# A change to a kernel

A Trainium2 kernel in Tile. Each change is traced through the code before it is run; then its result is given, and at the end why.

## The inputs

From the reference program:

~~~python
D_MODEL = 1024
BATCH = 1
SEQ = 1024
DEPTH = 1
GMLP_WIDTH = 512
GMLP_GROUPS = 8
GMLP_HEAD = GMLP_WIDTH // GMLP_GROUPS
CHUNK = 128
S5_WIDTH = 256
S5_GROUP_CH = 16
S5_GROUPS = S5_WIDTH // S5_GROUP_CH
S5_STATE = 64
P_TOTAL = 2 * GMLP_WIDTH + S5_WIDTH + 2 * D_MODEL
N_EXPERTS = 16
CAPACITY_FACTOR = 2
EXPERT_FF = 2048
EPS = 1e-6
HEAD_DIM = 128
HEADS_PER_GROUP = 4
DILATION_GROUPS = ((128, 1), (512, 4), (2048, 16))
N_GROUPS = 3
ATT_WIDTH = HEADS_PER_GROUP * HEAD_DIM
QKV_WIDTH = N_GROUPS * ATT_WIDTH
BAND_BLOCK = 128
LRU_WIDTH = D_MODEL
LRU_BLOCKS = 16
LRU_BLOCK_DIM = LRU_WIDTH // LRU_BLOCKS
CONV_WIDTH = 4
LRU_C = 8.0
N_BRANCHES = 2
NORM_EPS = 1e-6
NEG_INF = -1e30
SPLIT_SIZES = (QKV_WIDTH, QKV_WIDTH, QKV_WIDTH, ATT_WIDTH, LRU_WIDTH, LRU_WIDTH, N_BRANCHES * D_MODEL)
IN_WIDTH = 3 * QKV_WIDTH + ATT_WIDTH + 2 * LRU_WIDTH + N_BRANCHES * D_MODEL
_drawn_inputs = setup_inputs
def setup_inputs(seed=0):
    out = dict(first_inputs(seed))
    for name, value in second_inputs(seed + 1).items():
        if name != "x":
            out[name + "_2"] = value
    return out
def setup_inputs(seed=0):
    import zlib
    import numpy as np
    out = dict(_drawn_inputs(seed))
    spreads = {}
    factors = {'norm1_g': 3.227,
     'b_gate': 8.0,
     'gmlp_ln_g': 6.155,
     'gmlp_ln_b': 5.856,
     's5_lam_re': 200.0,
     's5_lam_im': 24.304,
     's5_log_dt': 79.424,
     's5_b_re': 149.784,
     's5_b_im': 140.304,
     's5_c_re': 172.504,
     's5_c_im': 107.4,
     's5_b_glu': 23.855,
     'norm2_g': 4.029,
     'final_g': 2.755,
     'b_mod_2': 4.299,
     'g_pre_2': 3.155,
     'conv_b_2': 6.723,
     'b_rg_2': 64.0,
     'b_ig_2': 64.0,
     'g_post_2': 11.455}
    for name, (base, spread) in spreads.items():
        noise = np.random.default_rng([zlib.crc32(name.encode()), seed]).standard_normal(out[name].shape)
        drawn = base * np.exp(spread * noise) if base else spread * noise
        out[name] = __import__('jax').numpy.asarray(drawn.astype(out[name].dtype))
    for name, factor in factors.items():
        out[name] = (out[name] * factor).astype(out[name].dtype)
    return out
~~~

## The kernel

This version passes the check below. Parts that the changes do not touch are left out, as marked.

~~~python
import math
import numpy as np
import concourse.bass as bass
import concourse.tile as tile
from concourse import mybir
from contextlib import ExitStack
F32 = mybir.dt.float32
FR = mybir.dt.float32r
BF = mybir.dt.bfloat16
I32 = mybir.dt.int32
AF = mybir.ActivationFunctionType
OP = mybir.AluOpType
# ... lines 13 to 26 left out
SMW = _lay([("ident", 128), ("anti", 128), ("ones", 128), ("g1", 8), ("bg", 16), ("bs", 8), ("bglu", 2),
            ("lre", 16), ("lim", 16), ("ldt", 16), ("dsk", 16), ("wr", 128), ("own", 16),
# ... lines 29 to 41 left out
def prep(inp):
# ... lines 43 to 53 left out
    def put(n, v):
        c, w = SM[n]
        sm[:v.shape[0], c:c + w] = v
    put("ident", np.eye(128, dtype=f))
    put("anti", np.eye(128, dtype=f)[::-1])
    put("ones", np.ones((128, 128), f))
    put("g1", a["norm1_g"][0].reshape(8, 128).T)
    put("bg", a["b_gate"][0].reshape(16, 128).T)
    put("bs", a["gmlp_b_s"][0].T)
    put("bglu", a["s5_b_glu"][0].reshape(2, 128).T)
    sp = lambda v: v.reshape(2, 8, 128).transpose(2, 0, 1).reshape(128, 16)
    put("lre", sp(a["s5_lam_re"][0]))
    put("lim", sp(a["s5_lam_im"][0]))
    put("ldt", sp(np.repeat(a["s5_log_dt"][0][:, :, None], 64, 2)))
    put("dsk", a["s5_d"][0].T)
    put("wr", a["w_router"][0].reshape(8, 128, 16).transpose(1, 0, 2).reshape(128, 128))
    put("g2c", a["norm2_g"][0].reshape(8, 128).T)
    colv = lambda v: v.reshape(-1, 128).T
    put("cT", colv(a["c_2"][0]))
    put("bsh", colv(a["b_mod_2"][0, :1024]))
    put("bsc", colv(a["b_mod_2"][0, 1024:2048]))
    put("gpre", colv(a["g_pre_2"][0]))
    put("fgc", colv(a["final_g"]))
# ... lines 77 to 90 left out
    put("own", (ee[:, None] == np.arange(16)[None, :]).astype(f))
# ... lines 92 to 131 left out
    o["wsT"] = np.ascontiguousarray(a["gmlp_w_s"][0].transpose(2, 0, 1)).reshape(128, 1024)
# ... lines 133 to 138 left out
class K:
    def __init__(s, tc, ins, ctx):
        s.tc, s.nc, s.i, s.ctx = tc, tc.nc, ins, ctx
        s.pp = ctx.enter_context(tc.tile_pool(name="pp", bufs=8, space=PSUM))
        s.dp = ctx.enter_context(tc.tile_pool(name="dp", bufs=1, space=DRAM))
        s.base = ctx.enter_context(tc.tile_pool(name="base", bufs=1))
        s.pool = s.base
# ... lines 146 to 161 left out
    def t(s, shape, tag, bufs=1, dt=F32, pool=None):
        return (pool or s.pool).tile(shape, dt, name=s.nm(tag), tag=tag, bufs=bufs)
    def g(s, tag, bufs=1, dt=F32, pool=None):
        return s.t([128, 1024], tag, bufs, dt, pool)
    NR, NH = 4, 3
    def a(s, dt=FR):
        return s.t([128, 1024], "A", 16, dt, s.base)
    MW = (1152, 1152, 1152, 1040, 1040, 1040)
    def m(s, q, n=1024, dt=F32):
        return s.t([128, s.MW[q]], f"m{q}", 1, dt, s.base)[:, :n]
    def wraw(s, n=1024):
        return s.t([128, n], "wr", s.NR, pool=s.base)
    def wload(s, src, eng=None):
        raw = s.wraw()
        (eng or s.nc.sync).dma_start(raw, src)
        return raw
    def split(s, raw, hi=None, lo=None, eng=None):
        if hi is None:
            hi = s.g("wh", s.NH, FR, s.base)
            lo = s.g("wl", s.NH, FR, s.base)
# ... lines 182 to 226 left out
    def expm1(s, x, n, new):
        v = s.nc.vector
        xc, k, r, p, e = (new(n) for _ in range(5))
        ki = new(n).bitcast(I32)
# ... lines 231 to 250 left out
class Pair:
    OPS = dict(P1="11", P2="12", P3="s4", P4="22", P5="s1", P6="s2", P7="s3")
    def __init__(s, k, srcs, places, part, done, new=None):
        s.k, s.o, s.part, s.done, s.t = k, places, part, done, None
        s.new = new or (lambda n: k.t([128, 1024 if n == "t12" else 512], n, 2 if n == "p1" else 1))
# ... lines 256 to 258 left out
    def sums(s, eng=None):
        eng = eng or s.k.nc.vector
        s.t = s.new("t12")
# ... lines 262 to 272 left out
    def D(s):
        k = s.k
        s.d = k.g("wh", k.NH, FR, k.base), k.g("wl", k.NH, FR, k.base)
        k.split(s.raw[0][:, 512:], s.d[0][:, :512], s.d[1][:, :512])
    def product(s, p, n, w, o, start):
        for kk in range(4):
# ... lines 279 to 282 left out
    def first(s):
# ... lines 284 to 286 left out
        s.p1 = s.new("p1")
# ... lines 288 to 291 left out
    def rest(s, after):
# ... lines 293 to 295 left out
        u2 = s.new("u2")
# ... lines 297 to 300 left out
        u5 = s.new("u5")
# ... lines 302 to 312 left out
class Mod:
    def __init__(s, k):
        s.k, s.n = k, 0
        c, nc = k.c, k.nc
        s.sc = k.t([128, 8], "msc", pool=k.base)
        nc.scalar.activation(s.sc, c("cT"), AF.Sigmoid)
        nc.vector.tensor_tensor(s.sc, s.sc, c("cT"), op=OP.mult)
        k.gs, k.sh = k.t([128, 8], "mgs", pool=k.base), k.t([128, 8], "msh", pool=k.base)
        k.gpd = k.dp.tile([128, 1024], F32, name="gpd", tag="gpd")
    def step(s, tag):
        k, nc = s.k, s.k.nc
        V = nc.vector
        th, kk = s.n // 8, s.n % 8
        s.n += 1
        raw = k.wload(k.i["w_mod"][kk * 128:(kk + 1) * 128, th * 1024:(th + 1) * 1024])
        if kk == 0:
            s.acc = k.g(tag)
            V.tensor_scalar(s.acc, raw, s.sc[:, 0:1], None, op0=OP.mult)
        else:
            V.scalar_tensor_tensor(s.acc, raw, s.sc[:, kk:kk + 1], s.acc, op0=OP.mult, op1=OP.add)
        if kk < 7:
            return
        c = k.c
        ones = c("ones")
        if th < 2:
            p = k.ps("pb")
            for m in range(8):
                k.mm(p[:, m:m + 1], s.acc[:, m * 128:(m + 1) * 128], ones[:, :1], True, True)
            if th == 0:
                V.tensor_tensor(k.sh, p[:, :8], c("bsh"), op=OP.add)
            else:
                V.tensor_tensor(k.gs, p[:, :8], c("bsc"), op=OP.add)
                V.scalar_tensor_tensor(k.gs, k.gs, 1.0, c("gpre"), op0=OP.add, op1=OP.mult)
                V.tensor_tensor(k.gs, k.gs, c("fgc"), op=OP.mult)
        else:
            gp, bg = k.wraw(), k.wraw()
            for t, n in ((gp, "gpost"), (bg, "bgate2")):
                a = k.i[n]
                nc.sync.dma_start(t, bass.AP(tensor=a.tensor, offset=a.offset, ap=[[0, 128], [1, 1024]]))
            for h in range(2):
                hs = slice(h * 512, h * 512 + 512)
                p = k.ps("pb")
                k.mm(p, ones, s.acc[:, hs], True, True)
                V.tensor_tensor(bg[:, hs], p, bg[:, hs], op=OP.add)
                V.tensor_tensor(gp[:, hs], gp[:, hs], bg[:, hs], op=OP.mult)
            nc.sync.dma_start(k.gpd, gp)
def block2(k, out, dbg=None):
    nc, i, c = k.nc, k.i, k.c
    V, S, SY, GP = nc.vector, nc.scalar, nc.sync, nc.gpsimd
# ... lines 362 to 364 left out
    halves = [slice(0, 512), slice(512, 1024)]
# ... lines 366 to 368 left out
    sq = k.t([128, SQW], "sq", pool=k.base)
# ... lines 370 to 376 left out
        SY.dma_start(t, bass.AP(tensor=a.tensor, offset=a.offset, ap=[[0, 128], [1, 1024]]))
    class Spill:
        def __init__(s, dst):
            s.dst = dst
        def one(s, h, p):
            st = k.t([128, 512], "st", 2)
            S.activation(st, p, AF.Copy)
            SY.dma_start(s.dst[:, halves[h]], st)
        def two(s, h, a, b):
            st = k.t([128, 512], "st", 2)
            V.tensor_tensor(st, a, b, op=ADD)
            SY.dma_start(s.dst[:, halves[h]], st)
    class Keep:
        def __init__(s, dst):
            s.dst = dst
        def one(s, h, p):
            S.activation(s.dst[:, halves[h]], p, AF.Copy)
        def two(s, h, a, b):
            V.tensor_tensor(s.dst[:, halves[h]], a, b, op=ADD)
    class Merge:
        def __init__(s, m, q):
            s.dst, s.gate = yd[m], k.m(q)
            SY.dma_start(s.gate, mgd[8 + m])
            S.activation(s.gate, s.gate, AF.Sigmoid)
        def one(s, h, p):
            st = k.t([128, 512], "st", 2)
            V.tensor_tensor(st, p, s.gate[:, halves[h]], op=MUL)
            SY.dma_start(s.dst[:, halves[h]], st)
        def two(s, h, a, b):
            st = k.t([128, 512], "st", 2)
            V.tensor_tensor(st, a, b, op=ADD)
            V.tensor_tensor(st, st, s.gate[:, halves[h]], op=MUL)
            SY.dma_start(s.dst[:, halves[h]], st)
    hgd = [dram(f"hgd{f}") for f in range(8)]
    hsd = {n: [dram(f"h{n}d{x}") for x in range(2)] for n in ("s1", "s2", "s3", "s4")}
# ... lines 412 to 416 left out
    col = dict(q=Q0, k=K0, v=V0)
    running, pending = [], []
    def tick():
        if running and next(running[0], running) is running:
# ... lines 421 to 441 left out
    def part(n, kk, of=ops):
        sl = slice((kk % 2) * 512, (kk % 2) * 512 + 512)
        return tuple(z[kk // 2][:, sl] for z in of[n])
    def pairs(n):
# ... lines 446 to 449 left out
        return Pair(k, [src for src, _ in cols[n]], [mk for _, mk in cols[n]], lambda x, kk: part(x, kk, ops if n < NI else gops), done)
    lam = cq("lam")
    z8 = lambda: k.t([128, 8], k.nm("sp"), pool=pq)
    ax, s_, s2, pz, mx = z8(), z8(), z8(), z8(), z8()
    m8, p4 = z8(), z8()
    def softplus():
        hold(V.scalar_tensor_tensor(ax, lam, -1.0, lam, op0=MUL, op1=OP.min), 3)
        z, _ = k.expm1(ax, 8, lambda n: z8())
        V.tensor_scalar(s2, z, 2.0, None, op0=ADD)
        V.reciprocal(s2, s2)
        V.tensor_tensor(s_, z, s2, op=MUL)
        V.tensor_tensor(s2, s_, s_, op=MUL)
        V.tensor_scalar(pz, s2, 1.0 / 19, None, op0=MUL)
        for n in (17, 15, 13, 11, 9, 7, 5, 3):
            V.scalar_tensor_tensor(pz, pz, 1.0 / n, s2, op0=ADD, op1=MUL)
# ... lines 465 to 469 left out
    def lru(f, u):
# ... lines 471 to 474 left out
        ws = [tuple(k.t([128, 128], n + q, 1, FR) for q in "hl") for n in ("wrg", "wig")]
        for raw, w in zip((uc, r), ws):
# ... lines 477 to 480 left out
        for j in (1, 2, 3):
            V.scalar_tensor_tensor(uc, u[:, 3 - j:1027 - j], cw[:, j:j + 1], uc, op0=MUL, op1=ADD)
            yield
        if "uc" in dbg:
            SY.dma_start(dbg["uc"][f * 128:(f + 1) * 128, :], uc)
        yield
        uh, ul = k.split(uc, k.m(4, 1024, FR), k.m(3, 1024, FR))
        yield
        P = []
        for wh, wl in ws:
            for hs in halves:
                P.append(k.ps("pb"))
                k.mm3(P[-1], wh, wl, uh[:, hs], ul[:, hs], True, True)
            if not P[2:]:
                yield
        ig, d = k.m(3), k.m(4)
        for p, (b, o, hs) in zip(P, ((b, o, hs) for b, o in (("brg", r), ("big", ig)) for hs in halves)):
            S.activation(o[:, hs], p, AF.Sigmoid, bias=cq(b)[:, fs])
        yield
# ... lines 500 to 503 left out
        yield
        S.activation(r, r, AF.Copy, scale=0.5, bias=0.5)
        V.scalar_tensor_tensor(d, t, 1.0, r, op0=ADD, op1=MUL)
        yield
        V.scalar_tensor_tensor(r, d, -2.0, r, op0=ADD, op1=MUL)
        S.activation(t, t, AF.Sqrt)
        yield
        V.tensor_scalar(d, r, -2.0, -1.0, op0=MUL, op1=ADD)
        yield
# ... lines 513 to 515 left out
        yield
        S.activation(sg, sg, AF.Silu)
        V.tensor_tensor(uc, uc, r, op=MUL)
        yield
# ... lines 520 to 522 left out
        yield
        V.tensor_tensor(r, r, sg, op=MUL)
        SY.dma_start(hgd[f], r)
    def sums():
        lo, hi = halves
        todo = None
        for x in range(5):
            if x < 4:
# ... lines 531 to 533 left out
                yield
            if todo:
                put, g_, r_, t_ = todo
                GP.tensor_tensor(t_[:, lo], g_[:, hi], r_[:, hi], op=ADD)
                put("s1", t_[:, lo])
                GP.tensor_tensor(g_[:, hi], g_[:, lo], g_[:, hi], op=SUB)
                put("s3", g_[:, hi])
                yield
                GP.tensor_tensor(t_[:, hi], t_[:, lo], g_[:, lo], op=SUB)
                put("s2", t_[:, hi])
                GP.tensor_tensor(r_[:, lo], r_[:, lo], t_[:, hi], op=SUB)
                put("s4", r_[:, lo])
                yield
            todo = (lambda n, z, x=x: SY.dma_start(hsd[n][x // 2][:, halves[x % 2]], z)), g, r, t
# ... lines 548 to 557 left out
    class Head:
# ... lines 559 to 567 left out
        def turn_v(s):
            s.v = k.m(3)
            for h in range(2):
# ... lines 571 to 573 left out
                S.activation(s.v[:, halves[h]], p, AF.Copy)
# ... lines 575 to 628 left out
    def attention():
# ... lines 630 to 633 left out
        yield
        yield
        for x in range(len(units) + 1):
# ... lines 637 to 644 left out
            yield
# ... lines 646 to 651 left out
            yield
# ... lines 653 to 658 left out
        for j in range(4):
            R = nxt
            yield
# ... lines 662 to 670 left out
            yield
# ... lines 672 to 678 left out
            for g in range(3):
                V.tensor_tensor(o3[g], o3[g], bc(w[:, g], 2, 128), op=MUL)
                yield
            V.tensor_tensor(o3[0], o3[0], o3[1], op=ADD)
            yield
# ... lines 684 to 686 left out
            yield
            for h, hs in enumerate(halves):
# ... lines 689 to 693 left out
    xs = [k.a(F32) for _ in range(8)]
    def room(n):
        z = [k.g("S", 12, FR) if n in ("s2", "s3", "s4") else k.a() for _ in range(4)]
# ... lines 697 to 705 left out
    y, yh, yl, oh = (k.g("S", 12, dt) for dt in (F32, FR, FR, FR))
# ... lines 707 to 710 left out
    for h, hs in enumerate(halves):
        S.activation(yh[:, hs], Dn[h], AF.Copy, scale=prob)
        V.scalar_tensor_tensor(yl[:, hs], Dn[h], prob, yh[:, hs], op0=MUL, op1=SUB)
    for h, hs in enumerate(halves):
# ... lines 715 to 717 left out
    p0, p1 = pairs(0), pairs(1)
    a2 = [k.g("S", 12) for _ in range(4)]
    for tt in range(4, 8):
        SY.dma_start(xs[tt], k.acc[rows(tt), :])
    F = [k.m(q) for q in range(4)]
# ... lines 723 to 749 left out
    va, vb = (k.t([128, 8], "sq1", 2) for _ in range(2))
    zs = []
    for t4 in range(4):
        for h, hs in enumerate(halves):
# ... lines 754 to 762 left out
    p0.A(GP)
# ... lines 764 to 766 left out
    p0.sums(GP)
    p1.sums(GP)
    a11 = [F[kk][:, :512] for kk in range(4)]
    a12 = [F[kk][:, 512:1024] for kk in range(4)]
    for kk in range(8):
        dst = (a11 + a12)[kk]
# ... lines 773 to 776 left out
    p0.B()
    hold(k.parts[1], 1)
    dg = norms(vb)
    p0.first()
    room("s1")
    room("s2")
    a21 = [z[:, :512] for z in a2]
    a22 = [z[:, 512:] for z in a2]
    s1 = [k.m(4 + kk // 2)[:, :1024] if kk % 2 == 0 else None for kk in range(4)]
    s1 = [s1[kk // 2 * 2][:, (kk % 2) * 512:(kk % 2) * 512 + 512] for kk in range(4)]
    for kk in range(4):
        turned(1, kk, a21[kk], dg)
        turned(1, kk + 4, a22[kk], dg)
        V.tensor_tensor(s1[kk], a21[kk], a22[kk], op=ADD)
        V.tensor_tensor(a21[kk], a11[kk], a21[kk], op=SUB)
        V.tensor_tensor(a11[kk], s1[kk], a11[kk], op=SUB)
        split("s2", kk, a11[kk])
        GP.tensor_tensor(a12[kk], a12[kk], a11[kk], op=SUB)
    p1.first()
    p0.second()
# ... lines 797 to 799 left out
    room("s3")
    p0.C()
    p0.D()
    for n, z in (("s1", s1), ("s3", a21), ("22", a22)):
        for kk in range(4):
            split(n, kk, z[kk])
    room("s4")
    for kk in range(4):
        x = split("s4", kk, a12[kk])
# ... lines 809 to 812 left out
    def gload(n):
        raws[n] = []
        for x in range(2):
# ... lines 816 to 821 left out
            for y, hs in enumerate(halves):
                SY.dma_start(z[:, hs], hgd[(4 if n[1] == "2" else 0) + 2 * x + y][:, halves[n[0] == "2"]])
    def gput(n, then=None):
        z = [k.g("S", 12, FR) if n in ("s2", "s3", "s4") else k.a() for _ in range(4)]
# ... lines 826 to 830 left out
    def gated(js):
        for j in js:
            o, g = k.m((4 + j) % 6), k.wraw()
# ... lines 834 to 841 left out
    late = {(NI - 1, 3): lambda: gput("11", "s1"), (NI - 1, 0): lambda: gput("s2", "s3"), (NI - 1, 1): lambda: gput("12", "s4"),
            (NI - 1, 2): lambda: gput("s1", "22"), (NI - 1, 4): lambda: gput("s3"), (NI, 3): lambda: gput("s4"), (NI, 0): lambda: gput("22"),
            (NP - 2, 0): lambda: gated((0, 1)), (NP - 1, 0): lambda: osplit((0, 1)), (NP - 1, 1): lambda: gated((2, 3)),
            (NP - 1, 2): lambda: osplit((2, 3))}
    pair = [p0, p1]
    for n in range(NP):
        if n > 1:
            if n == NI - 1:
                while running:
                    tick()
                for z in ("11", "s2", "12"):
                    gload(z)
            pair[n].first()
# ... lines 855 to 859 left out
        if n + 1 < NP and n:
            pair.append(pairs(n + 1))
        def after(x):
            if x == 3:
                if n > 1:
                    pair[n].second()
                    pair[n].D()
            elif n + 1 < NP:
                if n or x:
                    (pair[n + 1].A, pair[n + 1].B, pair[n + 1].C)[x]()
# ... lines 870 to 874 left out
        pair[n].rest(after)
# ... lines 876 to 881 left out
    B = lambda dt=FR: k.g("B", 16, dt)
    def fproj(w, nk, xh, xl):
        raw = k.wraw()
        n = nk * 128
        SY.dma_start(raw[:, :n], w)
        wh, wl = k.g("wh", k.NH, FR, k.base), k.g("wl", k.NH, FR, k.base)
        k.split(raw[:, :n], wh[:, :n], wl[:, :n])
        ps = []
        for hs in halves:
            p = k.ps("pa")
            for kk in range(nk):
                cs = slice(kk * 128, kk * 128 + 128)
                k.mm3(p, wh[:, cs], wl[:, cs], xh[kk][:, hs], xl[kk][:, hs], kk == 0, kk == nk - 1)
            ps.append(p)
        return ps
    oh, ol = zip(*O)
    M, wo = [], []
    for m in range(8):
# ... lines 900 to 904 left out
        for h, hs in enumerate(halves):
# ... lines 906 to 916 left out
    for tt in range(8):
# ... lines 918 to 923 left out
        for h, hs in enumerate(halves):
# ... lines 925 to 935 left out
        for h, hs in enumerate(halves):
# ... lines 937 to 940 left out
def block1(k, dbg=None):
    nc, i = k.nc, k.i
    V, S, PE, SY, GP = nc.vector, nc.scalar, nc.tensor, nc.sync, nc.gpsimd
# ... lines 944 to 951 left out
    k.pb = PB.__enter__()
    P1 = k.tc.tile_pool(name="P1", bufs=1)
    k.pool = P1.__enter__()
    w_in, xT = i["w_in"], i["xT"]
    ws_p, xh, xl = [], [], []
    for kk in range(8):
        raw = k.wload(xT[kk * 128:(kk + 1) * 128, :])
        if kk % 4 == 0:
            ws_p.append(k.split(k.wload(w_in[4, kk // 4])))
        h, l = k.a(), k.a()
        S.activation(h, raw, AF.Copy, scale=c("g1")[:, kk:kk + 1])
        V.scalar_tensor_tensor(l, raw, c("g1")[:, kk:kk + 1], h, op0=OP.mult, op1=OP.subtract)
        xh.append(h)
        xl.append(l)
    s5raw = k.g("s5raw")
    SY.dma_start(s5raw, i["s5"])
    pv = [k.split(k.wload(w_in[2, q])) for q in range(2)]
    ps_s = [k.ps("pb") for _ in range(4)]
    for kk in range(8):
        wh, wl = ws_p[kk // 4]
        for j in range(8):
            o = ps_s[j // 2][:, (j % 2) * 256:(j % 2) * 256 + 256]
            sl = slice(j, T, 8)
            cs = slice((kk % 4) * 256, (kk % 4) * 256 + 256)
            k.mm3(o, xh[kk][:, sl], xl[kk][:, sl], wh[:, cs], wl[:, cs], kk == 0 and j % 2 == 0, kk == 7)
    vs = [k.g("U", 4, pool=k.pb) for _ in range(4)]
    def project(c0, hc, pc=None, pair=False):
        pc = pc or [k.split(k.wload(w_in[c0 // 256 + hc, q])) for q in range(2)]
        for tt in range(8):
            if not pair or tt % 2 == 0:
                p = k.ps()
            o = p[:, tt % 2 * 256:tt % 2 * 256 + 256] if pair else p[:, :256]
            for kk in range(8):
                wh, wl = pc[kk // 4]
                cs = slice((kk % 4) * 256, (kk % 4) * 256 + 256)
                sl = slice(tt * 128, tt * 128 + 128)
                k.mm3(o, xh[kk][:, sl], xl[kk][:, sl], wh[:, cs], wl[:, cs], kk == 0, kk == 7)
            yield o, tt, vs[tt // 2][:, (tt % 2) * 512 + hc * 256:(tt % 2) * 512 + hc * 256 + 256]
    ssq = k.t([128, 8], "ssq")
    xpv = i["xp"].rearrange("(c j) d -> c j d", j=8)
    for j in range(8):
        xj = k.m(j % 4)
        SY.dma_start(xj, xpv[:, j, :])
        S.activation(k.m(4 + j % 2), xj, AF.Square, accum_out=ssq[:, j:j + 1])
    V.tensor_scalar(ssq, ssq, 1.0 / D, EPS, op0=OP.mult, op1=OP.add)
    r_p = k.rsqrt(ssq, 8, "rq")
    rd = k.m(4)
    V.tensor_tensor(rd.rearrange("p (c j) -> p c j", j=8), bc(ident, 2, 8), bc(r_p, 1, 128), op=OP.mult)
    r_bc = k.g("r_bc", pool=k.pb)
    for h in range(2):
        p = k.ps("pb")
        k.mm(p, ones, rd[:, h * 512:(h + 1) * 512], start=True, stop=True)
        S.activation(r_bc[:, h * 512:(h + 1) * 512], p, AF.Copy)
    r_t = k.t([128, 8], "r_t", pool=k.pb)
    V.tensor_tensor(rd.rearrange("p (n t) -> p n t", n=8), r_bc.rearrange("p (n t) -> p n t", n=8), bc(ident, 1, 8), op=OP.mult)
    V.tensor_reduce(r_t, rd.rearrange("p (n t) -> p n t", n=8), axis=AX.X, op=OP.add)
    ss = [k.g("s", 2) for _ in range(2)]
    for j in range(8):
        for hf in range(2):
            p = ps_s[j // 2][:, (j % 2) * 256 + hf * 128:(j % 2) * 256 + hf * 128 + 128].rearrange("p (g h) -> p g h", h=16)
            S.activation(ss[hf].rearrange("p (g j h) -> p g j h", g=8, j=8)[:, :, j, :], p, AF.Copy, scale=r_p[:, j:j + 1])
    v0 = list(project(512, 0, pv, True))
    pv = [k.split(k.wload(w_in[3, q])) for q in range(2)]
    if "s" in dbg:
        for hf in range(2):
            SY.dma_start(dbg["s"][:, hf * 1024:(hf + 1) * 1024], ss[hf])
    def put_v(o, tt, d):
        S.activation(d, o, AF.Gelu, scale=r_t[:, tt:tt + 1])
    def put_u(o, tt, d):
        t = k.t([128, 512], "gt", 2)[:, :256]
        S.activation(t, o, AF.Gelu, scale=r_t[:, tt:tt + 1])
        V.tensor_tensor(d, d, t, op=OP.mult)
    halves = [slice(0, 512), slice(512, 1024)]
    sd = {(n, kk): k.dp.tile([128, 1024], F32, name=f"{n}x{kk}", tag=f"{n}x{kk}") for n in ("s1", "s2", "s3", "s4") for kk in range(4)}
    def combine(kk):
        x = [k.wload(xT[f * 128:(f + 1) * 128, :]) for f in (kk, kk + 4)]
        for z, f in zip(x, (kk, kk + 4)):
            S.activation(z, z, AF.Copy, scale=c("g1")[:, f:f + 1])
        a11, a21, a12, s1 = (z[:, h] for z in x for h in halves)
        V.tensor_tensor(s1, a21, s1, op=OP.add)
# ... lines 1032 to 1039 stand in the diff
    def gate(m):
        wh, wl = k.split(k.wload(i["w_ing"][m, 0]))
        for nh in range(2):
            p = k.ps()
            gt = k.t([128, 512], "gt", 2)
            ns = slice(nh * 512, nh * 512 + 512)
            for kk in range(8):
                cs = slice(kk * 128, kk * 128 + 128)
                k.mm3(p, wh[:, cs], wl[:, cs], xh[kk][:, ns], xl[kk][:, ns], kk == 0, kk == 7)
            V.tensor_tensor(gt, p, r_bc[:, ns], op=OP.mult)
            S.activation(gt, gt, AF.Sigmoid, bias=c("bg")[:, m:m + 1])
            SY.dma_start(gd[m][:, ns], gt)
    def layernorm(n):
        v = vs[n // 2][:, (n % 2) * 512:(n % 2) * 512 + 512]
        st = k.t([128, 6], "bst", 2)
        ag = k.t([128, 2], "bag", 2)
        V.bn_stats(st, v)
        V.bn_aggr(ag, st)
        ve = k.t([128, 1], "bve", 2)
        V.tensor_scalar(ve, ag[:, 1:2], EPS, None, op0=OP.add)
        rs = k.rsqrt(ve, 1, "bn")
        V.tensor_scalar(v, v, ag[:, 0:1], rs, op0=OP.subtract, op1=OP.mult)
        V.tensor_tensor(v, v, ln[:, :512], op=OP.mult)
        V.tensor_tensor(v, v, ln[:, 512:], op=OP.add)
    def spatial(g):
        p = k.ps()
        vg = lambda q: vs[q].rearrange("p (n c) -> p n c", n=2)[:, :, g * 64:(g + 1) * 64]
        for q in range(4):
            k.mm(p[:, q * 128:(q + 1) * 128], wsT[:, g * 128:(g + 1) * 128], vg(q), start=True, stop=True)
        for q in range(4):
            S.activation(vg(q), p[:, q * 128:(q + 1) * 128].rearrange("p (n c) -> p n c", n=2), AF.Identity, bias=c("bs")[:, g:g + 1])
    gen = s5(k, s5raw, ss)
    next(gen)
    wsT, ln = k.g("wsT"), k.g("ln")
    for a in v0:
        put_v(*a)
    for a in project(512, 1, pv):
        put_v(*a)
    SY.dma_start(wsT, i["wsT"])
    for q, n in enumerate(("lng", "lnb")):
        a = i[n]
        SY.dma_start(ln[:, q * 512:(q + 1) * 512], bass.AP(tensor=a.tensor, offset=a.offset, ap=[[0, 128], [1, 512]]))
    next(gen)
    for m in range(4):
        gate(m)
        layernorm(2 * m)
        layernorm(2 * m + 1)
# ... lines 1087 to 1102 stand in the diff
    mod = Mod(k)
    class Gate:
        def __init__(s, m):
            s.m = m
        def put(s, h, gt, p):
# ... lines 1108 to 1129 stand in the diff
        f, h = {"11": (kk, 0), "12": (kk + 4, 0), "22": (kk + 4, 1), "s4": (kk, 1)}[n]
        return xh[f][:, halves[h]], xl[f][:, halves[h]]
    places = lambda m: [lambda: Gate(m), lambda: Gate(m + 1)]
    pairs = [None] * 16
    def pair(m):
        def new(n):
            if n == "u2":
                return pairs[m].p1
            if n == "p1":
# ... lines 1139 to 1168 stand in the diff
            SY.dma_start(dbg["y5"][hf * 128:(hf + 1) * 128, :], yT[hf])
    P1.__exit__(None, None, None)
    raw = k.wraw()
    SY.dma_start(raw[:, :SRW], i["sr"])
    S.activation(sr, raw[:, :SRW], AF.Copy)
    k.same, k.later, k.before, k.slots, k.cj = (sr[:, SR[n][0]:SR[n][0] + SR[n][1]] for n in ("same", "later", "before", "slots", "cj"))
    P2 = k.tc.tile_pool(name="P2", bufs=1)
    k.pool = P2.__enter__()
    yh, yl = [], []
    for hf in range(2):
        h, l = k.split(yT[hf], k.m(2 * hf, 1024, FR), k.m(2 * hf + 1, 1024, FR))
        yh.append(h)
        yl.append(l)
    wg = k.wraw()
    SY.dma_start(wg[:, :512], i["w_glu"][0, 0])
    wgh, wgl = k.g("wh", k.NH, FR, k.base), k.g("wl", k.NH, FR, k.base)
    k.split(wg[:, :512], wgh[:, :512], wgl[:, :512])
    bh, bl = [], []
    for m in range(2):
        sg = k.m(4 + m)
        for nh in range(2):
            p = k.ps()
            ns = slice(nh * 512, nh * 512 + 512)
            for kk in range(2):
                cs = slice(kk * 256 + m * 128, kk * 256 + m * 128 + 128)
                k.mm3(p, wgh[:, cs], wgl[:, cs], yh[kk][:, ns], yl[kk][:, ns], kk == 0, kk == 1)
            S.activation(sg[:, ns], p, AF.Sigmoid, bias=c("bglu")[:, m:m + 1])
        V.tensor_tensor(sg, sg, yT[m], op=OP.mult)
        if "br_b" in dbg:
            SY.dma_start(dbg["br_b"][m * 128:(m + 1) * 128, :], sg)
        h, l = k.split(sg, *((k.g("bb", 2, FR), k.g("bb", 2, FR)) if m == 0 else (k.g("r_bc", 1, FR, k.pb), k.g("yT", 2, FR, k.pb))))
        bh.append(h)
        bl.append(l)
    ah, al = [], []
    for m in range(4):
        h, l = k.g("ab", 8, FR), k.g("ab", 8, FR)
        for nh in range(2):
            p = k.ps("pb")
            for n in range(4 * nh, 4 * nh + 4):
                k.tr(p[:, (n % 4) * 128:(n % 4) * 128 + 128], vs[n // 2][:, (n % 2) * 512 + m * 128:(n % 2) * 512 + m * 128 + 128], ident)
            ns = slice(nh * 512, nh * 512 + 512)
            S.activation(h[:, ns], p, AF.Copy)
            V.tensor_tensor(l[:, ns], p, h[:, ns], op=OP.subtract)
        ah.append(h)
        al.append(l)
    mt = [[(k.a(), k.a()) for _ in range(2)] for _ in range(4)]
    for m in range(8):
        raw = k.wraw()
        SY.dma_start(raw[:, :768], i["w_ups"][m, 0])
        wh, wl = k.g("wh", k.NH, FR, k.base), k.g("wl", k.NH, FR, k.base)
        k.split(raw[:, :768], wh[:, :768], wl[:, :768])
        ga, gb = k.m(2 * (m % 2)), k.m(2 * (m % 2) + 1)
        SY.dma_start(ga, gd[m])
        SY.dma_start(gb, gd[8 + m])
        for nh in range(2):
            ns = slice(nh * 512, nh * 512 + 512)
            pa, pb = k.ps(), k.ps()
            for kk in range(4):
                cs = slice(kk * 128, kk * 128 + 128)
                k.mm3(pa, wh[:, cs], wl[:, cs], ah[kk][:, ns], al[kk][:, ns], kk == 0, kk == 3)
            for kk in range(2):
                cs = slice(512 + kk * 128, 512 + kk * 128 + 128)
                k.mm3(pb, wh[:, cs], wl[:, cs], bh[kk][:, ns], bl[kk][:, ns], kk == 0, kk == 1)
            V.tensor_tensor(ga[:, ns], pa, ga[:, ns], op=OP.mult)
            V.tensor_tensor(gb[:, ns], pb, gb[:, ns], op=OP.mult)
        V.tensor_tensor(ga, ga, gb, op=OP.add)
        if "merged" in dbg:
            SY.dma_start(dbg["merged"][m * 128:(m + 1) * 128, :], ga)
        for q in range(4):
            h, l = (z.rearrange("p (m j c) -> p m j c", m=4, j=2)[:, m % 4] for z in mt[q][m // 4])
            k.split(ga.rearrange("p (c j) -> p j c", j=8)[:, 2 * q:2 * q + 2, :], h, l)
    P2.__exit__(None, None, None)
    PB.__exit__(None, None, None)
    P3 = k.tc.tile_pool(name="P3", bufs=1)
    k.pool = P3.__enter__()
    wo = [k.split(k.wload(i["w_out"][q * 128:(q + 1) * 128, :]), *((k.g("wo", 12, FR), k.g("wo", 12, FR)) if q > 1 else ())) for q in range(8)]
    rt = Router(k)
    accv = k.acc.rearrange("(c j) d -> c j d", j=8)
    for j in range(8):
        xj = k.wload(xpv[:, j, :])
# ... lines 1249 to 1260 left out
        for _ in range(2 if j < 4 else 0):
            mod.step("ln")
# ... lines 1263 to 1265 left out
class Router:
    def __init__(s, k):
# ... lines 1268 to 1275 left out
        s.w = k.t([128, 128], "rw", pool=k.base)
        nc.vector.tensor_tensor(s.w.rearrange("p (k e) -> p k e", k=8), c("wr").rearrange("p (k e) -> p k e", k=8), bc(c("g2c"), 2, 16), op=OP.mult)
        s.P = k.t([128, 8, 16], "P", pool=k.base)
        s.rows = k.m(3)
        s.work = k.m(4)
    def tile(s, j, x1):
# ... lines 1282 to 1284 left out
        b = k.base
# ... lines 1286 to 1300 left out
        for kk in range(8):
# ... lines 1302 to 1334 left out
    def turned(s, b, c0, n):
# ... lines 1336 to 1339 left out
        t = k.t([128, 64], "rv", 2, pool=k.base)[:, :m]
# ... lines 1341 to 1371 left out
    def finish(s):
# ... lines 1373 to 1375 left out
        b = k.base
# ... lines 1377 to 1387 left out
        gt, ge, cnt = wk[:, :128], wb[:, :128], k.t([128, 2], "rcn", pool=b)
        V.tensor_scalar(gt, p[:, :128], tt, 0.0, op0=OP.is_gt, op1=OP.add, accum_out=cnt[:, 0:1])
# ... lines 1390 to 1404 left out
        V.scalar_tensor_tensor(sel, sel, 0.0, gt, op0=OP.add, op1=OP.add, accum_out=cnt[:, 1:2])
# ... lines 1406 to 1412 left out
        st = k.t([128, 128], "slotT", 1, BF, k.base)
        V.tensor_scalar(st, p[:, :128], -1.0, None, op0=OP.add)
        return st
def s5(k, raw, ss):
    nc, c = k.nc, k.c
    V, S, PE, SY = nc.vector, nc.scalar, nc.tensor, nc.sync
# ... lines 1419 to 1426 left out
    dt, _ = k.expm1(c("ldt"), 16, t16)
# ... lines 1428 to 1433 left out
    kk, r = t16(), t16()
    MAG = 12582912.0
    V.tensor_scalar(kk, th, 1.0 / (2 * math.pi), MAG, op0=MUL, op1=ADD)
    V.tensor_scalar(kk, kk, MAG, None, op0=SUB)
# ... lines 1438 to 1455 left out
    n2, wr, wi = t16(), t16(), t16()
# ... lines 1457 to 1465 left out
    cdiv(wr, mr, li, c("lre"), c("lim"), ADD)
# ... lines 1467 to 1488 left out
    tt(t2_, B[:, 0], W(wr), MUL)
    tt(t3_, B[:, 0], W(wi), MUL)
    tt(B[:, 0], t2_, t_, SUB)
    tt(t_, B[:, 1], W(wr), MUL)
    tt(B[:, 1], t3_, t_, ADD)
    def cmul(*many):
        for step in range(6):
            for (dr, di), (ar, ai), (br, bi), (t0, t1) in many:
                if step == 0:
                    tt(dr, ar, br, MUL)
                elif step == 1:
                    tt(t0, ai, bi, MUL)
                elif step == 2:
                    tt(di, ar, bi, MUL)
                elif step == 3:
                    tt(t1, ai, br, MUL)
                elif step == 4:
# ... lines 1506 to 1508 left out
    yT = k.yT = []
    for qd in range(4):
        yield
        p0 = 2 * qd
        def col(a):
            return a.rearrange("p (e q) -> p e q", e=2)[:, :, p0:p0 + 2]
# ... lines 1515 to 1517 left out
        bq = lambda v, r: v[:, r].rearrange("p (e q) h -> p e q h", e=2)[:, :, p0:p0 + 2]
# ... lines 1519 to 1540 left out
        ET = []
        for r in range(2):
            p = k.ps("pb", 4)
            for e in range(2):
                for q in range(2):
                    k.tr(p[:, (2 * e + q) * 128:(2 * e + q) * 128 + 128], BL[r][:, e, q].rearrange("p n h -> p (n h)"), ident)
            E = k.t([128, 516], f"s5E{r}")[:, :512]
            S.activation(E, p, AF.Copy)
            ET.append(E)
        dd = k.t([16, 4, 16], "s5D")
        tt(dd, bc(ident[:16, :16], 1, 4), bc(c("dsk")[:16, 4 * qd:4 * qd + 4], 2, 16), MUL)
        M = k.g("s5M")
        Mv = M.rearrange("p (e g n) -> p e g n", e=2, g=4)
        for e in range(2):
            KK = k.m(5)[:16, :960].rearrange("p (g n) -> p g n", g=4)
            nc.gpsimd.memset(KK[:, :, :112], 0.0)
            p = k.ps("pb", 4)
            for q in range(2):
                for r in range(2):
                    k.mm(p[:16, q * 256:(q + 1) * 256], BL[r][:, e, q, 7 - 7 * e, :], CB[r][:, e, q, :, :128], start=(r == 0), stop=(r == 1))
            S.activation(KK[:, :, 112:], p[:16, :].rearrange("p (g n) -> p g n", g=4), AF.Copy)
            if e == 0:
                tt(KK[:, :, 112:128], KK[:, :, 112:128], dd, ADD)
            for j in range(8):
                o = 16 * (j if e else 7 - j)
                SY.dma_start(Mv[16 * j:16 * j + 16, e], KK[:, :, o:o + 128])
        rot = k.g("s5rot")
        rv = [rot[:, r * 512:(r + 1) * 512].rearrange("p (e q c) -> p e q c", e=2, q=2) for r in range(2)]
        V.memset(rv[0][:, :, :, 0:1], 1.0)
        V.memset(rv[1][:, :, :, 0:1], 0.0)
        m = 1
        while m < 128:
            tv = [tm[:, r * 512:r * 512 + 4 * m].rearrange("p (e q c) -> p e q c", e=2, q=2) for r in range(2)]
            cmul(([v[:, :, :, m:2 * m] for v in rv], [v[:, :, :, :m] for v in rv], [bc(col(a), 3, m) for a in U[8 * m]], tv))
            m *= 2
        dk = bc(col(ea[:, 16:]), 3, 128)
        hf, g0 = qd // 2, 4 * (qd % 2)
        Uq = k.m(5)
        for e in range(2):
            p = k.ps("pb", 4)
            for g in range(4):
                a = ss[hf][:, (g0 + g) * 128:(g0 + g) * 128 + 128]
                if e == 0:
                    k.tr(p[:, g * 128:(g + 1) * 128], a, ident)
                else:
                    k.mm(p[:, g * 128:(g + 1) * 128], a, anti, start=True, stop=True)
            S.activation(Uq[:, e * 512:(e + 1) * 512], p, AF.Copy)
        X = []
        for r in range(2):
            p = k.ps("pb", 4)
            for e in range(2):
                for q in range(2):
                    for gl in range(2):
                        d = 2 * e + q
                        k.mm(p[gl * 64:gl * 64 + 64, d * 128:d * 128 + 128], ET[r][:, d * 128 + gl * 64:d * 128 + gl * 64 + 64],
                                  Uq[:, e * 512 + (2 * q + gl) * 128:e * 512 + (2 * q + gl) * 128 + 128], start=True, stop=True)
            X.append(p)
        rr, ri = rot[:, :512], rot[:, 512:]
        Z = k.m(3)
        W_ = k.m(2, 1152)
        zr, zi = Z[:, :512], Z[:, 512:]
        tv, tw = tm[:, :512], tm[:, 512:]
        tt(zr, X[0], rr, MUL)
        tt(tv, X[1], ri, MUL)
        tt(zi, X[1], rr, MUL)
        tt(tw, X[0], ri, MUL)
        tt(zr, zr, tv, ADD)
        tt(zi, zi, tw, SUB)
        wr_, wi_ = W_[:, :512], W_[:, 512:1024]
        for d in range(4):
            ds = slice(128 * d, 128 * d + 128)
            for w_, z_ in ((wr_, zr), (wi_, zi)):
                V.tensor_tensor_scan(out=w_[:, ds], data0=dk[:, d // 2, d % 2], data1=z_[:, ds], initial=0.0, op0=MUL, op1=ADD)
        St = [k.t([128, 516], f"s5E{r}").rearrange("p (d c) -> p d c", d=4) for r in range(2)]
        v3 = lambda a: a.rearrange("p (d c) -> p d c", d=4)
        for r in range(2):
            nc.gpsimd.memset(St[r][:, :, 0:1], 0.0)
        tt(St[0][:, :, 1:], v3(wr_), v3(rr), MUL)
        tt(v3(tv), v3(wi_), v3(ri), MUL)
        tt(St[1][:, :, 1:], v3(wr_), v3(ri), MUL)
        tt(v3(tw), v3(wi_), v3(rr), MUL)
        tt(St[0][:, :, 1:], St[0][:, :, 1:], v3(tv), SUB)
        tt(St[1][:, :, 1:], St[1][:, :, 1:], v3(tw), ADD)
        oq = k.m(3)
        for e in range(2):
            p = k.ps("pb", 4)
            for q in range(2):
                for r in range(2):
                    k.mm(p[:, q * 256:(q + 1) * 256], St[r][:, 2 * e + q, 0:128], CB[r][:, e, q, :, 16:], start=(r == 0), stop=False)
                for gl in range(2):
                    g = 2 * q + gl
                    k.mm(p[:, g * 128:(g + 1) * 128], Uq[:, e * 512 + g * 128:e * 512 + g * 128 + 128], Mv[:, e, g, :], start=False, stop=(gl == 1))
            ov = oq[:, e * 512:(e + 1) * 512].rearrange("p (j g h) -> p g j h", j=8, g=4)
            S.activation(ov, p.rearrange("p (g j h) -> p g j h", g=4, j=8), AF.Copy)
        if qd % 2 == 0:
            yt = k.g("yT", 2, pool=k.pb)
            yT.append(yt)
        rows = slice((qd % 2) * 64, (qd % 2) * 64 + 64)
        yv = yt.rearrange("p (c j) -> p j c", j=8)
        for jh in range(2):
            p = k.ps("pb", 4)
            for j in range(4 * jh, 4 * jh + 4):
                o = p[rows, (j % 4) * 128:(j % 4) * 128 + 128]
                k.mm(o, oq[:, j * 64:j * 64 + 64], ident, start=True, stop=False)
                k.mm(o, oq[:, 512 + (7 - j) * 64:512 + (7 - j) * 64 + 64], anti, start=False, stop=True)
            S.activation(yv[rows, 4 * jh:4 * jh + 4, :], p[rows, :].rearrange("p (j c) -> p j c", j=4), AF.Gelu)
    yield
def moe(k, dbg=None):
    nc, i, c = k.nc, k.i, k.c
    V, S, SY, GP = nc.vector, nc.scalar, nc.sync, nc.gpsimd
    dbg = dbg or {}
    ident = c("ident")
    PM = k.tc.tile_pool(name="PM", bufs=1)
    k.pool = PM.__enter__()
    NE, NF = 16, 2048
    cnt = [0]
    turns = ["A"] * 16 + ["wr"] * 4 + ["mr"] * 4
    first = ["A"] * 16 + ["th", "tl"] + ["wr"] * 4 + ["mr"] * 4 + [5, 4]
    MH = 3
    def piece(src):
        n = cnt[0]
        cnt[0] += 1
        q = first[n] if n < len(first) else turns[(n - len(first)) % len(turns)]
        raw = (k.a(F32) if q == "A" else k.wraw() if q == "wr" else k.g("mr", 4) if q == "mr"
               else k.m(q) if q in range(6) else k.g(q))
        if len(first) + 3 <= n < len(first) + 6:
            x = GP.dma_start(raw, src)
            k.tc.add_manual_dep(x.ins, k.rows.ins.name, ORDER, reason="the rows first")
        else:
            SY.dma_start(raw, src)
        h, l = (k.g("wh", k.NH, FR, k.base), k.g("wl", k.NH, FR, k.base)) if n % 2 == 0 else (k.g("mh", MH, FR), k.g("ml", MH, FR))
        a = S.activation(h, raw, AF.Copy)
        if n < 6:
            k.tc.add_manual_dep(a.ins, k.route.ins.name, ORDER, reason="routing first")
        (GP if n < 6 else V).tensor_tensor(l, raw, h, op=OP.subtract)
        return h, l
    def gather(e):
        oh = k.t([128, 8, 128], "oh", 1, BF)
        sl = k.slotT.rearrange("p (j e) -> p j e", j=8)[:, :, e]
        x = V.tensor_tensor(oh, bc(k.slots, 1, 8), bc(sl, 2, 128), op=OP.is_equal)
        if e == 1:
            k.tc.add_manual_dep(x.ins, k.first.ins.name, ORDER, reason="the first expert first")
        p = k.ps("pb")
        cj = k.cj.rearrange("p (j t) -> p j t", t=2)
        for j in range(8):
            k.mm(p[:, :2], oh[:, j, :], cj[:, j, :], j == 0, j == 7)
        a = k.t([128, 1], "ixa", 2)
        ix = k.t([128, 1], "ix", 3, I32) if e < NE - 1 else k.t([128, 1], "lix", 1, I32, k.base)
        S.activation(a, p[:, 0:1], AF.Copy, scale=8.0)
        x = V.tensor_tensor(ix, a, p[:, 1:2], op=OP.add)
        if e == 0:
            k.first = x
        if e == NE - 1:
            k.token = k.t([128, 1], "token", pool=k.base)
            V.tensor_tensor(k.token, a, p[:, 1:2], op=OP.add)
        xs = k.m(e % 2, 1040)
        x = GP.indirect_dma_start(out=xs, out_offset=None, in_=k.h2[:, :],
                                  in_offset=bass.IndirectOffsetOnAxis(ap=ix[:, :1], axis=0))
        if e == 0:
            k.rows = x
        return ix, xs
    def transposed(src, tag, bufs):
        h, l = k.g(tag + "h", bufs, FR), k.g(tag + "l", bufs, FR)
        for q in range(2):
            p = k.ps("pb")
            for m in range(4):
# ... lines 1707 to 1712 left out
        for kk in range(8):
# ... lines 1714 to 1724 left out
    def gate(u):
        e, h = units[u]
        G[u] = [k.ps("pa") for _ in range(2)]
        product(lambda kk: i["w_gate"][e, h, kk], X[e][2], True, True, G[u])
    def up(u):
# ... lines 1730 to 1733 left out
        P = [k.ps("pa") for _ in range(2)]
# ... lines 1735 to 1738 left out
    def down(u, tag="t"):
        e, h = units[u]
        x = transposed(hid[u], tag, 1 if tag == "t" else 2)
        if h == 0:
            Dn[e] = [k.ps("pb") for _ in range(2)]
        product(lambda kk: i["w_down"][e, h * 1024 + kk * 128:h * 1024 + kk * 128 + 128, :], x, h == 0, h == 1, Dn[e])
        if h == 1:
            ix, xs, _ = X[e]
# ... lines 1747 to 1756 left out
    gate(0)
    n = len(units)
    for u in range(n - 1):
# ... lines 1760 to 1765 left out
        gate(u + 1)
# ... lines 1767 to 1791 left out
~~~

## The check

Each version is built for the chip and then run in the instruction-level simulator with its race detector on. The run must end, and the outputs must be finite and agree with the reference within bounds. A version can fail by a data race, a semaphore race, a deadlock, NaN or inf, wrong values, a read of memory that it has not written, or a refusal by the build. The simulator fills memory that was never written with NaN and refuses most reads of bytes that still belong to an earlier tile. Tile gives a tile its slot at its first write; tiles of one tag take their slots in the order in which the code first writes them, while other ready work may be reordered; a deadlock over slots is found when the kernel is built.

## Change 1, to the kernel above

~~~diff
--- before.py
+++ after.py
@@ -1032,8 +1032,8 @@
         V.tensor_tensor(a21, a11, a21, op=OP.subtract)
         V.tensor_tensor(a11, s1, a11, op=OP.subtract)
         V.tensor_tensor(a12, a12, a11, op=OP.subtract)
-        for n, z in (("s2", a11), ("s1", s1), ("s3", a21), ("s4", a12)):
-            t = k.t([128, 1024], "wr", k.NR, FR, k.base)
+        for tag, n, z in zip(("ln", "wsT", "ln", "wsT"), ("s2", "s1", "s3", "s4"), (a11, s1, a21, a12)):
+            t = k.g(tag, 1, FR)
             k.split(z, *(t[:, h] for h in halves))
             SY.dma_start(sd[n, kk], t.bitcast(F32))
     gd = [k.dp.tile([128, 1024], F32, name=f"gd{m}", tag=f"gd{m}") for m in range(16)]
@@ -1087,16 +1087,16 @@
     next(gen)
     for m in range(4, 7):
         gate(m)
-        combine(m - 4)
     for g in range(8):
         spatial(g)
     next(gen)
-    combine(3)
-    for hc in range(2):
-        for a in project(0, hc):
-            put_u(*a)
+    combine(0)
+    combine(1)
+    for a in project(0, 0):
+        put_u(*a)
+    for a in project(0, 1):
+        put_u(*a)
     next(gen)
-    yT = k.yT
     if "br_a" in dbg:
         for q in range(4):
             SY.dma_start(dbg["br_a"].rearrange("(n t) c -> t n c", t=128)[:, 2 * q:2 * q + 2, :], vs[q].rearrange("p (n c) -> p n c", n=2))
@@ -1108,22 +1108,21 @@
             V.tensor_tensor(gt, p, r_bc[:, halves[h]], op=OP.mult)
             S.activation(gt, gt, AF.Sigmoid, bias=c("bg")[:, s.m:s.m + 1])
             SY.dma_start(gd[s.m][:, halves[h]], gt)
+        def new(s):
+            return k.wraw()[:, :512] if s.m > 13 else k.t([128, 512], "gt", 2)
         def one(s, h, p):
-            s.put(h, k.t([128, 512], "gt", 2), p)
+            s.put(h, s.new(), p)
         def two(s, h, a, b):
-            gt = k.t([128, 512], "gt", 2)
+            gt = s.new()
             V.tensor_tensor(gt, a, b, op=OP.add)
             s.put(h, gt, gt)
+    combine(2)
+    yT = k.yT
     gate(7)
-    spare = dict(s2=[k.g(n, b, FR) for n, b in (("s", 2), ("s", 2), ("s5raw", 1), ("s5M", 1))],
-                 s1=[k.m(q, 1024, FR) for q in range(4)],
-                 s3=[k.g("s5rot", 1, FR), k.g("wsT", 1, FR), k.m(4, 1024, FR), k.m(5, 1024, FR)])
-    for n in ("s2", "s1", "s3"):
-        for kk in range(4):
-            SY.dma_start(spare[n][kk].bitcast(F32), sd[n, kk])
-    for kk in range(4):
-        for z, h in zip((xh, xl), halves):
-            SY.dma_start(z[kk][:, halves[1]].bitcast(F32), sd["s4", kk][:, h])
+    gate(8)
+    combine(3)
+    gate(9)
+    spare = {}
     def part(n, kk):
         if n in spare:
             return tuple(spare[n][kk][:, h] for h in halves)
@@ -1139,30 +1138,38 @@
                 return k.t([128, 516], f"s5E{m // 2 % 2}")[:, :512]
             return k.t([128, 512], "gt", 2) if n == "u5" else k.g("s5t")
         pairs[m] = Pair(k, [i["w_ing"][m, 0], i["w_ing"][m + 1, 0]], places(m), part, lambda n: None, new)
-    pair(8)
-    p0 = pairs[8]
+    pair(10)
+    p0 = pairs[10]
     p0.A()
     p0.B()
     p0.first()
     p0.second()
+    spare.update(s2=[k.g(n, b, FR) for n, b in (("s", 2), ("s", 2), ("s5raw", 1), ("s5M", 1))],
+                 s1=[k.m(q, 1024, FR) for q in range(4)],
+                 s3=[k.g("s5rot", 1, FR), k.g("wsT", 1, FR), k.m(4, 1024, FR), k.m(5, 1024, FR)])
+    for n in ("s2", "s1", "s3"):
+        for kk in range(4):
+            SY.dma_start(spare[n][kk].bitcast(F32), sd[n, kk])
+    for kk in range(4):
+        for z, h in zip((xh, xl), halves):
+            SY.dma_start(z[kk][:, halves[1]].bitcast(F32), sd["s4", kk][:, h])
     p0.C()
     p0.D()
-    for m in range(8, 16, 2):
-        if m > 8:
+    for m in range(10, 16, 2):
+        if m > 10:
             pairs[m].first()
         if m < 14:
             pair(m + 2)
         def after(x):
             if x == 3:
-                if m > 8:
+                if m > 10:
                     pairs[m].second()
                     pairs[m].D()
             elif m < 14:
                 (pairs[m + 2].A, pairs[m + 2].B, pairs[m + 2].C)[x]()
-            if m > 8:
-                mod.step("ln")
+            mod.step("ln")
         pairs[m].rest(after)
-        for _ in range(2 if 8 < m < 14 else 0):
+        for _ in range(2 if m < 14 else 0):
             mod.step("ln")
     if "y5" in dbg:
         for hf in range(2):
~~~

### Trace

1. The diff, hunk by hunk.
   - `combine`: the four staging tiles move from tag `wr` (4 slots, base) to `ln` and `wsT` (1 slot each, FR, pool P1). The DRAM keys `sd[n, kk]` stay.
   - Middle: `combine(0..3)` is rescheduled to 0 and 1 after `spatial`, 2 before `gate(7)`, and 3 between `gate(8)` and `gate(9)`. The `hc` loop is unrolled. `yT = k.yT` moves down.
   - `Gate.new`: for m = 14 and 15 the staging tile is `k.wraw()[:, :512]` (tag `wr`), otherwise `gt`.
   - Gates 8 and 9 come from `gate`. `spare` starts empty and is filled after `p0.second()`.
   - Pairs start at 10. The `mod.step` conditions change.

2. `combine`'s zip. The triples are (ln, s2, a11), (wsT, s1, s1), (ln, s3, a21) and (wsT, s4, a12), so the name-to-data mapping is the old one. The four ops before the loop are unchanged. `k.g(tag, 1, FR)` is [128,1024] at 4 bytes, exactly the size that `k.g("wsT")` and `k.g("ln")` already reserve in P1, so no space is added. Both 512-column halves are written by `k.split` before `SY.dma_start(sd[n, kk], t.bitcast(F32))` reads 1024 columns. No unwritten byte is stored.

3. Does `combine` take `ln` or `wsT` while the old contents are needed? The last read of `ln` is `layernorm(7)`, in the `range(4)` loop. The last read of `wsT` is `spatial(7)`. `combine(0)` is written after both. The closures `layernorm` and `spatial` are not called again. In trip kk=0 the s3 tile is the second `ln` tile and waits for the s2 store. That store needs only the s2 split, so no cycle arises. Trip kk=3 behaves the same, its last `wsT` tile being s4. The next `wsT` tile is `spare["s3"][1]`, which waits for that store and nothing later. The next `ln` tile is the accumulator of `mod.step("ln")`, in pair 10's `rest`, after all four combines. Closed.

4. The `wr` ring in `combine`. Two `k.wload` tiles are held per call, and the outputs are no longer in the ring. Demand falls from up to two open inputs plus outputs to two of 4 slots.

5. `next(gen)`. `s5` yields at qd = 0..3 and once at the end, 5 in all. The calls stand before `wsT, ln = ...`, after the `lnb` load, after the gate 0..3 loop, after `spatial`, and after `put_u`: 5 still. `k.yT` is bound as a list at the first of them, and the second `yT` tile is appended by qd = 2. `yT = k.yT` now follows the last call, and no printed line between the old and new places reads `yT`. Closed. `project(0, 0)` and `project(0, 1)` are the unrolled loop, consumed in the same order.

6. Gates 8 and 9 from `gate`. It loads `i["w_ing"][m, 0]` and slices it as eight 128-column K blocks. The question is whether rows m ≥ 8 are packed the same way. The packing lines are left out. `Pair` receives whole `w_ing[m, 0]` and `w_ing[m + 1, 0]`, and `D` takes `s.raw[0][:, 512:]`, the columns into which the upper K half of one output block was loaded. This agrees with part "12" using `xh[kk + 4]`. The printed lines thus show one [128,1024] tile per m, K blocks in order, and nothing that depends on m. `gate` writes `gd[8]` and `gd[9]`, both halves, with bias column `bg[:, m]`, as `Gate` did. Gates 0–9 and pairs 10, 12, 14 cover m = 0..15 once each.

7. `gate(8)` and `gate(9)` need full-width `xh` and `xl`. The only overwrite is `z[kk][:, halves[1]]` with s4, now written after `gate(9)` and after `p0.second()`. It is a write after read on tiles that Tile tracks. Closed.

8. `spare` is empty during `p0.first()` and `p0.second()`. Would either ask for s1, s2 or s3? A miss for those in the fallback dictionary would raise KeyError at build time. Their bodies are left out. In `block2`, `p0.first()` runs before `split("s2", ...)`, so `first` needs only products available then, P1 on "11".
   For `second`, `block2` runs it before s1, s3, 22 and s4 are split, which leaves 11, 12 or s2. `D` is always called after `second`, and NH = 3 weight slots hold A, B and C. `D` is a fourth pair of `wh`/`wl`, so `second` is plausibly the last use of A's weights, B11 and B21, which is P2 on "12". `rest` creates `u2`, the P1 + P6 sum, so s2 belongs there. Both operands lie in `halves[0]`, which the s4 load does not touch. This supports the new placement without proving it from the missing lines.

9. Who writes the `spare` tiles before their first read? The 12 loads for s2, s1 and s3 and the 8 half loads for s4 stand before `pairs[10].rest(after)`, the first user. Their DRAM sources `sd[..., 0..3]` are written by `combine(0)` through `combine(3)`, all earlier. The Trainium skill's DMA page says same-queue DMAs are not ordered, so a completion wait is needed. Tile's dependency on the DRAM tile `sd[n, kk]` supplies it.
   For the slots, `s` (2), `s5raw`, `s5M`, `s5rot` and `m0`–`m5` were last used in `s5`, finished at the fifth `next`. `p0.A` through `second` use, among others, `s5t`, `s5E1`, `gt`, `wr`, `wh` and `wl`, none of which is in `spare`.

10. Does starting at m = 10 break the alternating `p1` buffers? `s5E{m // 2 % 2}` gives 1 for 10, 0 for 12 and 1 for 14. Neighbours still differ, and `u2` returns the same pair's `p1`. At m = 10, `first` is skipped, `pair(12)` is made, and `after(0..2)` calls A, B and C of 12. At m = 12, `first` runs and `after(3)` does `second` and `D`. At m = 14 no pair is made and no A, B or C is called. `pairs[8]` is never dereferenced.

11. Mod steps. The old count was pairs 10, 12 and 14 at four `after` calls each (12), plus 2+2 after pairs 10 and 12, giving 16. The later loop adds 8, for a total of 24 = 3 × 8. The new count is 12 in `after` for m = 10, 12, 14, plus 2 each for m = 10 and 12: 16 again. Step 16 closes th = 1 before `P1.__exit__`, so no accumulator crosses the pool.

12. `Gate.new` at m = 14 and 15. The tile is a base `wr` tile of which 512 columns are written, and `SY.dma_start(gd[s.m][:, halves[h]], gt)` reads just those 512. `two` writes `gt` before `put` reads it. VectorE reads at most one PSUM operand in `put`, with `r_bc` in SBUF.
   Can the ring of 4 lock? Pair 14 holds `s.raw[1]` until `C` and `s.raw[0]` until `D`, and `mod.step` needs one that its own VectorE op frees. A gate tile needs only product results and `r_bc`, and its store frees it. None waits for a later `wr` tile. The final `gp, bg` pair of mod comes only after P3 opens. Closed.

13. Weighing. No fault follows from the printed lines. The riskiest new access is `part` during `p0.first()` and `p0.second()` with an empty `spare`. It is closed as far as visible by `block2` calling `p0.first()` before s2 exists and by `D` following `second`. The reuse of `ln` and `wsT` is closed by `spatial` and `layernorm` ending earlier. The forecast is that the version builds, runs to the end and agrees with the reference. The residual doubt lies in the omitted `Pair` bodies and the `w_ing` packing.

Verdict before the run: it passes the check (chance of passing: 88 in 100).

### Result

The version passed the check.

## Why change 1 passed

A near version produced NaN or inf:

~~~text
NonfiniteError: s4x3_645 has 65536 nan elements, 100%
~~~

From that version to this one (the hunks that bear on the fault; 5 others are left out):

~~~diff
--- before.py
+++ after.py
@@ -1081,5 +1081,4 @@
         SY.dma_start(ln[:, q * 512:(q + 1) * 512], bass.AP(tensor=a.tensor, offset=a.offset, ap=[[0, 128], [1, 512]]))
     next(gen)
-    combine(0)
     for m in range(4):
         gate(m)
@@ -1087,5 +1086,4 @@
         layernorm(2 * m + 1)
     next(gen)
-    combine(1)
     for m in range(4, 7):
         gate(m)
@@ -1093,8 +1091,10 @@
         spatial(g)
     next(gen)
-    combine(2)
-    for hc in range(2):
-        for a in project(0, hc):
-            put_u(*a)
+    combine(0)
+    combine(1)
+    for a in project(0, 0):
+        put_u(*a)
+    for a in project(0, 1):
+        put_u(*a)
     next(gen)
     if "br_a" in dbg:
@@ -1109,11 +1109,18 @@
             S.activation(gt, gt, AF.Sigmoid, bias=c("bg")[:, s.m:s.m + 1])
             SY.dma_start(gd[s.m][:, halves[h]], gt)
+        def new(s):
+            return k.wraw()[:, :512] if s.m > 13 else k.t([128, 512], "gt", 2)
         def one(s, h, p):
-            s.put(h, k.t([128, 512], "gt", 2), p)
+            s.put(h, s.new(), p)
         def two(s, h, a, b):
-            gt = k.t([128, 512], "gt", 2)
+            gt = s.new()
             V.tensor_tensor(gt, a, b, op=OP.add)
             s.put(h, gt, gt)
+    combine(2)
+    yT = k.yT
     gate(7)
+    gate(8)
+    combine(3)
+    gate(9)
     spare = {}
     def part(n, kk):
~~~

The change moves all four `combine` calls, and every `sd[n, kk]` tile has its only writer there. The later loads read `sd[n, kk]` for `kk` 0 to 3, then `sd["s4", kk][:, h]`, so a lost call would leave DRAM tiles unwritten. This version keeps all four: `combine(0)`, `combine(1)`, `combine(2)`, and `combine(3)` between `gate(8)` and `gate(9)`, all ahead of the loads.

The near version has `combine(0)`, `combine(1)` and `combine(2)` but no `combine(3)`. The only line of that name in the printed hunks is an added one, and the 5 hunks left out are marked as not bearing on the fault. So `s4x3` was never stored. The message reports 65536 NaN elements, 100%: that is 128 × 512, one half of the [128,1024] tile, which is what each s4 load takes. `s2x3`, `s1x3` and `s3x3` had no writer either; that the s4 load was simply met first is likely, not shown.

The deciding rule is the check's: memory never written holds NaN. Tile orders a read after a write that is placed before it in the code, and cannot supply a missing one.

The staging tags are sound too: `layernorm(7)` and `spatial(7)` are the last readers of `ln` and `wsT` and precede `combine(0)`.

On a chip. No chip run of this version is shown, and a pass in the simulator leaves that open.

The trace in hindsight. The forecast was right. Step 9 decided it: the DRAM sources "are written by `combine(0)` through `combine(3)`, all earlier", exactly what the near version lacked. Step 3 closed the tag reuse and step 11's count of 16 plus 8 steps recounts correctly. Step 13 ranked the empty `spare` as riskiest, whereas the near run shows the missing-writer risk. Steps 6 and 8 rested on left-out lines (the `w_ing` packing and the bodies of `first` and `second`); the pass settles both for the simulator. Step 12 rested in part on how long a pair holds its raw tiles, and the build found no deadlock.

To carry over. When calls that each fill one index of a set of DRAM tiles are moved or unrolled, list every index the later loads read and match each to one remaining call placed before them.
